# A change to a kernel

A Trainium2 kernel in raw Bass. Each change is traced through the code before it is run; then its result is given, and at the end why.

## The inputs

From the reference program:

~~~python
D_MODEL = 1024
BATCH = 1
SEQ = 256
DEPTH = 2
HEAD_DIM = 64
HEADS_A = 8
VDIM_A = 2 * HEAD_DIM
WIDTH_A = HEADS_A * VDIM_A
DILATED_GROUPS = ((128, 1), (512, 4), (2048, 16))
N_GROUPS_B = 3
HEADS_PER_GROUP_B = 4
HEADS_B = N_GROUPS_B * HEADS_PER_GROUP_B
WIDTH_B = HEADS_PER_GROUP_B * HEAD_DIM
D_FF = 4 * D_MODEL
ROPE_THETA = 500000.0
ROT_FRACTION = 4
Q_BLOCK = 128
EPS = 1e-6
NEG_INF = -1e30
Q_A_COLS = HEADS_A * 2 * HEAD_DIM
K_A_COLS = HEADS_A * 2 * HEAD_DIM
V_A_COLS = HEADS_A * VDIM_A
QKV_B_COLS = HEADS_B * HEAD_DIM
GATE_COLS = 2 * D_MODEL
IN_COLS = Q_A_COLS + K_A_COLS + V_A_COLS + 3 * QKV_B_COLS + GATE_COLS
IN_SPLITS = (
    Q_A_COLS,
    Q_A_COLS + K_A_COLS,
    Q_A_COLS + K_A_COLS + V_A_COLS,
    Q_A_COLS + K_A_COLS + V_A_COLS + QKV_B_COLS,
    Q_A_COLS + K_A_COLS + V_A_COLS + 2 * QKV_B_COLS,
    Q_A_COLS + K_A_COLS + V_A_COLS + 3 * QKV_B_COLS,
)
DEPTH_2 = 1
CTX_LEN = 256
GRID_W = 64
HY_WIDTH = 512
HY_BANDS = 16
def setup_inputs(seed=0):
    out = dict(first_inputs(seed))
    for name, value in second_inputs(seed + 1).items():
        if name != "x":
            out[name + "_2"] = value
    return out
def setup_inputs(seed=0):
    import zlib
    import numpy as np
    out = dict(_drawn_inputs(seed))
    spreads = {}
    factors = {'norm_mix_g': 6.361,
     'qk_gain_a': 8.0,
     'lambda_a': 5.119,
     'subln_g_a': 4.854,
     'qk_gain_b': 8.0,
     'gate_bias': 8.0,
     'norm2_post_2': 4.232,
     'hy_conv_b_2': 33.172,
     'hy_ffn_b1_2': 24.168,
     'hy_ffn_b2_2': 30.2,
     'hy_freq_2': 64.0,
     'rw_w_up_2': 2.823,
     'rw_ln_g_2': 50.43,
     'rw_ln_b_2': 200.0,
     'norm1_pre_2': 3.863,
     'norm1_post_2': 6.365,
     'hy_ffn_w1_2': 8.0,
     'hy_ffn_w2_2': 8.0,
     'hy_ffn_w3_2': 8.0,
     'rw_a0_2': 4.477,
     'rw_r_k_2': 2.817,
     'rw_k_k_2': 3.422}
    for name, (base, spread) in spreads.items():
        noise = np.random.default_rng([zlib.crc32(name.encode()), seed]).standard_normal(out[name].shape)
        drawn = base * np.exp(spread * noise) if base else spread * noise
        out[name] = jnp.asarray(drawn.astype(out[name].dtype))
    for name, factor in factors.items():
        out[name] = (out[name] * factor).astype(out[name].dtype)
    return out
~~~

## The kernel

This version passes the check below. Parts that the changes do not touch are left out, as marked.

~~~python
from contextlib import ExitStack
import numpy as np
import concourse.bass as bass
from concourse import mybir
F32 = mybir.dt.float32
I32 = mybir.dt.int32
ALU = mybir.AluOpType
ACT = mybir.ActivationFunctionType
AX = mybir.AxisListType
P = 128
D = 1024
KT = D // P
# ... lines 13 to 322 left out
            if lev == 4 and n == 2:
                yield "exp", n
        for ci in range(2):
            yield "W6", g, ci
        for ci in range(2):
            yield "XT6", g, ci
    yield "S0", 3, 0
    yield "BK", 3, 0
    yield "U0", 3, 0
    yield "BK", 3, 1
    yield "U", 3, 0
    yield "Y", 3, 0
    yield "S", 3, 0
    yield "S0", 3, 1
    yield "gates2", 0
    yield "U0", 3, 1
    yield "gates2", 1
    yield "U", 3, 1
    yield "gates2", 2
    yield "Y", 3, 1
    yield "S", 3, 1
    yield "gates2", 3
def heads_of_turn(turn):
    return 2 * turn, 2 * turn + 1
class Jobs:
    def __init__(self):
        self.order, self.at, self.count, self.last_job_of_chunk = [], {}, {"v": 0, "s": 0}, {}
        self.row, self.before = {}, []
        add = self.add
        for n, c in enumerate(ADA_ORDER):
            if n == 2:
                for tt in range(TT):
                    for q in range(2):
                        add(("xT", tt, q), "v")
            if n == 3:
                add(("norm", "mix", 0), "s")
            self.modulations([("ada", 0, c)])
        self.modulations([])
        for l in range(DEPTH):
# ... lines 362 to 368 stand in the diff
                    add(("va", l, c, tt), "s", [("va", l, c)] if tt else [])
                if i >= 3:
                    add(("qr", l, i - 3), "v")
                if i < 14:
                    c = i // 2
# ... lines 374 to 379 stand in the diff
                    add(("vb", l, c, tt), "s", [("vb", l, c)] if tt else [])
            for h in range(HEADS_A + 2):
                if h < HEADS_A:
                    add(("sA", l, h, 0), "s")
                    add(("sA", l, h, 1), "s")
                    add(("gates", l, h), "s", [("gates", l, h // 2)] if h % 2 else [])
                if h >= 4 and h % 2 == 0:
                    add(("on", l, h // 2 - 2), "s")
                self.modulations(side_modulations(l, h))
                if 1 <= h <= HEADS_A:
                    add(("tA", l, h - 1), "s")
                if h >= 3 and h % 2 == 1:
                    add(("oA", l, h // 2 - 1), "v")
            for turn in range(4 + 1):
                if turn < 4:
                    for half in range(2):
                        for u in heads_of_turn(turn):
                            add(("sB", l, u, half), "v")
                if turn == 0:
                    add(("on", l, 3), "s")
                if turn < 4:
                    add(("branchA", l, 2 * turn), "v")
                    add(("branchA", l, 2 * turn + 1), "v", [("wa", l, turn)])
                self.modulations(side_modulations(l, HEADS_A + 2 + 2 * turn))
                if turn >= 1:
                    for third in range(3):
                        add(("tB", l, turn - 1, third), "s")
                    add(("oB", l, turn - 1), "v")
            self.modulations([])
            for j in range(8):
                add(("branchB", l, j), "v", [("wb", l, 0)] if j == 7 else [])
            for i in range(4):
# ... lines 412 to 422 stand in the diff
                add(("down", l, j), "v", [("down", l, j)])
                for key in mlp_modulations(l, "down", j):
                    add(key, "v", [key])
    def add(self, key, engine, chunks=()):
        n = len(self.order)
        self.at[key] = (n, engine, self.count[engine])
        self.count[engine] += 1
        self.order.append(key)
        for c in chunks:
            self.last_job_of_chunk[c] = n
    def modulations(self, now):
        for name, l, c in now:
            self.add((name + "_raw", l, c), "s", [(name, l, c)])
            self.row[name, l, c] = len(self.row)
        for name, l, c in self.before:
            self.add((name, l, c), "v")
        self.before = now
    def context(self, what, n):
        if what == "cT":
            for q in range(2):
                self.add(("cT", n, q), "v")
        elif what == "norm":
            self.add(("norm", "ctx", 0), "s")
        elif what == "f3":
            for k in (2 * n, 2 * n + 1):
                self.add(("f3", k), "v")
        else:
            self.add((what, 0), "v")
    def raw(self, i):
        self.add(("rw", i), "s", [("rw", 0, i // 4)] if i % 4 == 3 or i == RW_T - 1 else [])
    def gates2(self, i):
        self.add(("gates2", i), "s", [("gates2", 0, i // 2)] if i % 2 else [])
    def second_block(self):
        add = self.add
        add(("fH", 0), "s")
        add(("norm", "lat", 0), "s")
        for m in range(1, 4):
            add(("fH", m), "s")
# ... lines 461 to 564 left out
A_QK, A_VA, A_VB, A_GATES, A_OA, A_OB, A_WORK = 0, 7168, 9216, 10752, 14848, 16896, 17920
ARENA = 25344
B_FILT, B_CT, B_FEAT, B_FWD, B_HF, B_INV = 8192, 10240, 12288, 12544, 14592, 16640
# ... lines 568 to 578 left out
def build(nc, t, out):
# ... lines 580 to 596 left out
    with ExitStack() as ctx:
        def sb(name, shape, dt=F32):
            return ctx.enter_context(nc.sbuf_tensor(name, shape, dt))
        def sem(name):
            return ctx.enter_context(nc.semaphore(name))
        ring = sb("ring", [P, SLOTS * SLOT])
        arena = sb("arena", [P, ARENA])
        xT = sb("xT", [P, KT, SEQ])
        hT = sb("hT", [P, 2, KT, SEQ])
        cst = sb("cst", [P, NCONST])
        vec = sb("vec", [P, NVEC])
        rope = sb("rope", [P, 2, SEQ])
        mod = sb("mod", [P, 48, 2])
        mod_odd = sb("mod_odd", [P, 48, 1])
        mods = (mod, mod_odd)
        amp = sb("amp", [P, 6, KT])
        lamv = sb("lamv", [P, 8])
        gains = sb("gains", [P, 8])
        stat = sb("stat", [P, 64])
        bank = [ctx.enter_context(nc.psum_tensor(f"bank{n}", [P, 512], F32)) for n in range(BANKS)]
        def ar(at, *shape, parts=slice(0, P)):
            n = int(np.prod(shape))
            v = arena[parts, at:at + n]
            if len(shape) == 1:
                return v
            names = " ".join(f"d{i}" for i in range(len(shape)))
            return v.rearrange(f"p ({names}) -> p {names}", **{f"d{i}": s for i, s in enumerate(shape) if i})
        def col(name, i=0):
            return vec[:, VEC[name][0] + i:VEC[name][0] + i + 1]
        def cols_of(name):
            return vec[:, VEC[name][0]:VEC[name][0] + VEC[name][1]]
        def const(at, n=P):
            return cst[:, at:at + n]
        eps = col("eps")
        stack = cols_of("stack")
        ident, mean64, mean1024 = const(C_IDENT), const(C_MEAN64), const(C_MEAN1024)
        lam, posi = ar(1024, 512), ar(1536, SEQ).bitcast(I32)
        def raw_row(n):
            return ar(E_RAW + 512 * (n % 4), 512)
        def down_row(q):
            return ar(E_RAW + 256 * q, 256)
        def mod_row(key):
            return ar(A_WORK + 5120 + 512 * (jobs.row[key] % 4), 512)
        def sum_row(l, c):
            return ar((A_WORK + 5120 if l == 0 else B_HF) + 512 * (c % 2), 512)
        def mod_target(name, nl, c, n):
            to, bias = (mods[nl % 2], ("ada_b", nl)) if name == "ada" else (mod, "mod_b")
            return to[:, 4 * c:4 * c + 4, 0:n], wide(cols_of(bias)[:, 4 * c:4 * c + 4], n)
        def cond(i):
            return hT[:, 1, i].rearrange("p (a b) -> p a b", b=32)
        def wide(v, n):
            return v.unsqueeze(2).to_broadcast([v.shape[0], v.shape[1], n])
        def rep(v, n):
            return v.unsqueeze(1).to_broadcast([v.shape[0], n, v.shape[1]])
        slot_loaded = [sem(f"slot_loaded{i}") for i in range(EXPERT_SLOTS + 2)]
        bank_full = sem("bank_full")
        freed = {"v": sem("freed_vector"), "s": sem("freed_scalar")}
        vectors_loaded, const_loaded = sem("vectors_loaded"), sem("const_loaded")
        small_loaded, late_loaded = sem("small_loaded"), sem("late_loaded")
        x_loaded = sem("x_loaded")
        vector_chain, scalar_chain, pool_chain = sem("vector_chain"), sem("scalar_chain"), sem("pool_chain")
        angles_ready = sem("angles_ready")
        rope_ready = sem("rope_ready")
        cond_ready = sem("cond_ready")
        lam_sums = sem("lam_sums")
        lam_exp = sem("lam_exp")
        squares_ready = sem("squares_ready")
        scaled_ready = sem("scaled_ready")
        h_ready = sem("h_ready")
        qk_squared = sem("qk_squared")
        qk_normed = sem("qk_normed")
        qk_cos = sem("qk_cos")
        qk_roped = sem("qk_roped")
        rowmax_a, weights_a = sem("rowmax_a"), sem("weights_a")
        oa_squared, oa_ready = sem("oa_squared"), sem("oa_ready")
        rowmax_b, exp_b, weights_b = sem("rowmax_b"), sem("exp_b"), sem("weights_b")
        relu_ready = sem("relu_ready")
        mod_summed = sem("mod_summed")
        gated, mix_ready = sem("gated"), sem("mix_ready")
        stored = sem("stored")
        ctx_loaded, filter_loaded, fourier_loaded = sem("ctx_loaded"), sem("filter_loaded"), sem("fourier_loaded")
        lora_loaded, router_loaded = sem("lora_loaded"), sem("router_loaded")
        pads_zeroed, conv_done = sem("pads_zeroed"), sem("conv_done")
        filter_angle, filter_sin, abs_ready = sem("filter_angle"), sem("filter_sin"), sem("abs_ready")
        z_ready, product_ready, hyena_done = sem("z_ready"), sem("product_ready"), sem("hyena_done")
        lora_mixed, value_mixed, tanh_ready = sem("lora_mixed"), sem("value_mixed"), sem("tanh_ready")
        kk_raw, kk_squared, kk_ready = sem("kk_raw"), sem("kk_squared"), sem("kk_ready")
# ... lines 684 to 783 left out
        def score_b(u):
            return ar(A_WORK + 768 * (u % 4), 768)
# ... lines 786 to 851 left out
        def second_scalar(act, chain, free, norm, shifted):
# ... lines 853 to 858 left out
            def spectrum(m):
                copy(("fH", m), ar(B_HF + 512 * m, 512))
# ... lines 861 to 1041 left out
        def second_vector(dve, chain, free, norm):
# ... lines 1043 to 1089 left out
            for q in range(2):
                zr, zi = ar(B_ZF + 512 * q, 512), ar(B_ZF + 512 * (q + 2), 512)
                hr, hi = ar(B_HF + 512 * q, 512), ar(B_HF + 512 * (q + 2), 512)
# ... lines 1093 to 1407 left out
        def second_tensor(pe, start, finish, chunk, product, four_sums, turn, columns, norm, normed, done):
# ... lines 1409 to 1444 left out
            for ct in range(CT):
                b = start(("iy", ct))
                pe.wait_ge(product_ready, 1)
                finish(product(b[:, 0:SEQ], [(ar(B_HF, 4, HY_W)[:, m, ct * P:(ct + 1) * P], ar(B_INV, 4, SEQ)[:, m])
# ... lines 1449 to 1854 left out
        def _(pool):
# ... lines 1856 to 1859 left out
            pool.dma_start(ar(A_WORK, TT, D), t["x"].rearrange("(a p) d -> p a d", p=P)).then_inc(x_loaded, 16)
            pool.wait_ge(slot_loaded[FIRST_ADA - 1], 16)
            pool.dma_start(cst[:, C_LATE:], t["consts"][:, C_LATE:]).then_inc(late_loaded, 16)
            for l in range(DEPTH):
                for i in range(14):
# ... lines 1865 to 1868 left out
                    c = ar(A_WORK + 3072 + 512 * (i % 2), 2, SEQ)
                    nc.gpsimd.tensor_tensor(c, q, rep(rope[:, 0, :], 2), ALU.mult).then_inc(qk_cos, 1)
                for j in range(8):
                    pool.wait_ge(gated, 8 * l + j + 1)
                    mix = ar(A_QK + SEQ * j, SEQ)
                    nc.gpsimd.tensor_tensor(mix, mix, ar(A_WORK + SEQ * (j % 4), SEQ), ALU.add).then_inc(mix_ready, 1)
            second_pool(pool, chain)
        @block.scalar
        def _(act):
# ... lines 1878 to 1897 left out
            def modulations(now):
                for name, l, c in now:
                    b = filled(act, (name + "_raw", l, c))
                    free(nc.scalar.activation(mod_row((name, l, c)), b[:, :], ACT.Identity), (name + "_raw", l, c))
# ... lines 1902 to 1925 left out
            for n, c in enumerate(ADA_ORDER):
# ... lines 1927 to 1929 left out
                modulations([("ada", 0, c)])
            modulations([])
            for l in range(DEPTH):
# ... lines 1933 to 1938 left out
                modulations(side_modulations(l, MIX_NORM))
                def root(i):
# ... lines 1941 to 1943 left out
                    free(nc.scalar.activation(ar(A_WORK + 1024 + 512 * (i % 2), 512), b[:, :], ACT.Sqrt, bias=eps),
# ... lines 1945 to 1949 left out
                for i in range(17):
                    if i < 14:
                        b = filled(act, ("qk", l, i))
                        nc.scalar.activation(ar(A_WORK + 512 * (i % 2), 512), b[:, :], ACT.Square).then_inc(qk_squared, 1)
# ... lines 1954 to 1971 left out
                for h in range(HEADS_A + 2):
                    if h >= 4 and h % 2 == 0:
                        square_of_oa(h // 2 - 2)
                    if h < HEADS_A:
                        for c in range(2):
                            act.wait_ge(rowmax_a, 16 * l + 2 * h + c + 1)
                            b = filled(act, ("sA", l, h, c))
                            for qt in range(TT):
                                s = 16 * (h % 2) + 4 * c + qt
                                last = nc.scalar.activation(
                                    ar(A_WORK + 1024 * (h % 2) + 512 * c + SEQ * qt, SEQ), b[:, SEQ * qt:SEQ * qt + SEQ],
# ... lines 1983 to 1985 left out
                        for j in range(2):
                            last = nc.scalar.activation(ar(A_GATES + SEQ * (2 * h + j), SEQ), b[:, SEQ * j:SEQ * j + SEQ],
# ... lines 1988 to 1991 left out
                    modulations(side_modulations(l, h))
                    if 1 <= h <= HEADS_A:
                        b = filled(act, ("tA", l, h - 1))
                        free(nc.scalar.activation(ar(A_WORK + 3072 + 512 * ((h - 1) % 4), 512), b[:, :], ACT.Identity),
                             ("tA", l, h - 1))
                for turn in range(4 + 1):
# ... lines 1998 to 2006 left out
                    modulations(side_modulations(l, HEADS_A + 2 + 2 * turn))
                    if turn >= 1:
                        for third in range(3):
                            b = filled(act, ("tB", l, turn - 1, third))
                            free(nc.scalar.activation(ar(A_WORK + 3072 + 512 * third, 512), b[:, :], ACT.Identity),
                                 ("tB", l, turn - 1, third))
                modulations([])
# ... lines 2014 to 2017 left out
                modulations(side_modulations(l, MLP_NORM))
# ... lines 2019 to 2028 left out
        def _(dve):
# ... lines 2030 to 2052 left out
            def modulations(now):
                for name, l, c in before:
                    key = (name, l, c)
                    n = 1 if name == "ada" else 2
                    to, bias = mod_target(name, l, c, n)
                    b = filled(dve, key)
                    free(v.tensor_tensor(to, b[:, 0:4 * n].rearrange("p (a b) -> p a b", b=n), bias, ALU.add), key)
                before[:] = now
# ... lines 2061 to 2114 left out
            dve.wait_ge(angles_ready, 1)
            chain(v.tensor_scalar(ar(256, SEQ), ar(0, SEQ), PI / 2, None, ALU.add))
            chain(v.tensor_scalar(ar(768, SEQ), ar(256, SEQ), PI_IN, None, ALU.is_gt))
            chain(v.scalar_tensor_tensor(out=ar(256, SEQ), in0=ar(768, SEQ), scalar=-2 * PI, in1=ar(256, SEQ),
                                         op0=ALU.mult, op1=ALU.add))
            v.tensor_scalar(ar(256, SEQ), ar(256, SEQ), PI_IN, -PI_IN, ALU.min, ALU.max).then_inc(angles_ready, 1)
            for l in range(DEPTH):
                for i in range(2):
                    a = lam[:, 256 * l + 128 * i:256 * l + 128 * i + 128]
                    chain(v.tensor_tensor(ar(768, 64), a[:, 0:64], a[:, 64:128], ALU.mult))
                    last = v.tensor_reduce(lamv[:, 4 + 2 * l + i:5 + 2 * l + i], ar(768, 64), AX.X, ALU.add)
                    if (l, i) == (DEPTH - 1, 1):
                        last.then_inc(lam_sums, 1)
                    else:
                        chain(last)
            dve.wait_ge(lam_exp, 1)
            for l in range(DEPTH):
                chain(v.tensor_tensor(gains[:, 4 + l:5 + l], lamv[:, 2 * l + 1:2 * l + 2], lamv[:, 2 * l:2 * l + 1], ALU.subtract))
                chain(v.tensor_scalar(gains[:, 4 + l:5 + l], gains[:, 4 + l:5 + l], LAM_INIT[l], None, ALU.subtract))
            for n, c in enumerate(ADA_ORDER):
                if n == 2:
                    for tt in range(TT):
                        for q in range(2):
                            b = filled(dve, ("xT", tt, q))
                            free(v.tensor_copy(xT[:, 4 * q:4 * q + 4, tt * P:tt * P + P],
                                               b[:, :].rearrange("p (a b) -> p a b", b=P)), ("xT", tt, q))
                if n == 3:
                    rs = norm("mix", 0, None, None, None)
                modulations([("ada", 0, c)])
            for l in range(DEPTH):
                def amplitude(i, g, s, last_chunk):
                    emptied(dve, ("ada", l, last_chunk))
                    chain(v.scalar_tensor_tensor(out=amp[:, i, :], in0=mods[l % 2][:, s:s + 8, 0], scalar=1.0,
                                                 in1=cols_of((g, l)), op0=ALU.add, op1=ALU.mult))
                amplitude(0, "norm_mix_g", 8, 3)
                amp_mix = lambda k: amp[:, 0, k:k + 1]
                if l:
                    norm("mix", l, xT, amp_mix, hT[:, 0])
                else:
# ... lines 2154 to 2160 stand in the diff
                    if 1 <= i <= 14:
                        j = i - 1
                        b = filled(dve, ("qk", l, j))
                        emptied(dve, ("qn", l, j))
                        rs = ar(A_WORK + 1024 + 512 * (j % 2), 512)
                        chain(v.reciprocal(rs, rs))
                        g = 0 if j < 4 else 1 if j < 8 else 2 if j < 11 else 3
                        free(v.scalar_tensor_tensor(out=ar(A_QK + 512 * j, 512), in0=b[:, :], scalar=gains[:, g:g + 1],
                                                    in1=rs,
# ... lines 2170 to 2175 stand in the diff
                        s = ar(A_WORK + 2048 + 512 * (j % 2), 512)
                        if l == 0 and j == 0:
                            dve.wait_ge(rope_ready, 2)
                        free(v.tensor_tensor(s.rearrange("p (a b) -> p a b", b=SEQ),
                                             b[:, :].rearrange("p (a b) -> p a b", b=SEQ), rep(rope[:, 1, :], 2), ALU.mult),
                             ("qr", l, j))
                        emptied(dve, ("qr", l, j))
                        dve.wait_ge(qk_cos, 14 * l + j + 1)
                        v.tensor_tensor(ar(A_QK + 512 * j, 512), s, ar(A_WORK + 3072 + 512 * (j % 2), 512),
                                        ALU.add).then_inc(qk_roped, 1)
                def weights_of_head(h):
                    emptied(dve, ("sA", l, h, 1))
                    s, r = 16 * (h % 2), 40 + 4 * (h % 2)
                    v.reciprocal(stat[:, r:r + 2], stat[:, s + 2:s + 4])
                    chain(v.reciprocal(stat[:, r + 2:r + 4], stat[:, s + 6:s + 8]))
                    chain(v.tensor_scalar(stat[:, r + 2:r + 4], stat[:, r + 2:r + 4], gains[:, 4 + l:5 + l], None, ALU.mult))
                    p = ar(A_WORK + 1024 * (h % 2), 2, TT, SEQ)
                    for qt in range(TT):
                        w = ar(A_WORK + 2048 + 512 * (h % 2) + SEQ * qt, SEQ)
                        if h >= 2:
                            filled(dve, ("tA", l, h - 2))
                        chain(v.tensor_scalar(w, p[:, 0, qt], stat[:, r + qt:r + qt + 1], None, ALU.mult))
                        v.scalar_tensor_tensor(out=w, in0=p[:, 1, qt], scalar=stat[:, r + 2 + qt:r + 3 + qt], in1=w,
                                               op0=ALU.mult, op1=ALU.add).then_inc(weights_a, 1)
                chain(v.tensor_scalar(gains[:, 6:7], col(("subln_g", l)), 1.0 - LAM_INIT[l], None, ALU.mult))
                def norm_of_oa(p2):
                    emptied(dve, ("on", l, p2))
                    o = ar(A_OA + 512 * p2, 512)
                    chain(v.reciprocal(root_oa, root_oa))
                    v.scalar_tensor_tensor(out=o, in0=o, scalar=gains[:, 6:7], in1=root_oa,
                                           op0=ALU.mult, op1=ALU.mult).then_inc(oa_ready, 1)
                for h in range(HEADS_A + 2):
                    if h < HEADS_A:
                        for c in range(2):
                            b = filled(dve, ("sA", l, h, c))
                            s = 16 * (h % 2) + 4 * c
                            v.tensor_reduce(stat[:, s:s + 2], b[:, :].rearrange("p (a b) -> p a b", b=SEQ), AX.X, ALU.max,
                                            negate=True).then_inc(rowmax_a, 1)
                    if 1 <= h <= HEADS_A:
# ... lines 2215 to 2217 left out
                    modulations(side_modulations(l, h))
# ... lines 2219 to 2222 left out
                for turn in range(4 + 1):
# ... lines 2224 to 2233 left out
                            emptied(dve, ("sB", l, u, 1))
                            v.tensor_reduce(stat[:, 32 + u % 4:33 + u % 4], score_b(u), AX.X, ALU.max, negate=True).then_inc(rowmax_b, 1)
                    if turn >= 1:
                        earlier = heads_of_turn(turn - 1)
                        at = earlier[0] % 4
                        dve.wait_ge(exp_b, 8 * l + earlier[1] + 1)
                        chain(v.reciprocal(stat[:, 48 + at:50 + at], stat[:, 36 + at:38 + at]))
                        for u in earlier:
                            v.tensor_scalar(score_b(u), score_b(u), stat[:, 48 + u % 4:49 + u % 4], None, ALU.mult).then_inc(weights_b, 1)
                    if turn == 0:
                        norm_of_oa(3)
                    if turn < 4:
                        emptied(dve, ("gates", l, HEADS_A - 1))
                        for j in (2 * turn, 2 * turn + 1):
                            b = filled(dve, ("branchA", l, j))
                            free(v.tensor_tensor(ar(A_QK + SEQ * j, SEQ), b[:, 0:SEQ], ar(A_GATES + SEQ * j, SEQ), ALU.mult),
                                 ("branchA", l, j))
                    modulations(side_modulations(l, HEADS_A + 2 + 2 * turn))
                    if turn >= 1:
                        pair, qt = divmod(turn - 1, 2)
                        b = filled(dve, ("oB", l, turn - 1))
                        free(v.tensor_copy(ar(A_OB, 2, SEQ)[:, pair, qt * P:qt * P + P], b[:, 0:P]), ("oB", l, turn - 1))
                modulations([])
                emptied(dve, ("branchA", l, 7))
                for j in range(8):
                    b = filled(dve, ("branchB", l, j))
                    if j >= 4:
                        dve.wait_ge(mix_ready, 8 * l + j - 3)
                    free(v.tensor_tensor(ar(A_WORK + SEQ * (j % 4), SEQ), b[:, 0:SEQ], ar(A_GATES + SEQ * (8 + j), SEQ), ALU.mult),
                         ("branchB", l, j))
                    emptied(dve, ("branchB", l, j))
                    dve.sem_inc(gated, 1)
                for i in range(4):
                    b = filled(dve, ("wo", l, i))
                    for j in (2 * i, 2 * i + 1):
                        last = v.scalar_tensor_tensor(out=xT[:, j], in0=b[:, SEQ * (j % 2):SEQ * (j % 2) + SEQ],
                                                      scalar=mods[l % 2][:, 16 + j, 0:1], in1=xT[:, j], op0=ALU.mult, op1=ALU.add)
                    free(last, ("wo", l, i))
# ... lines 2272 to 2278 stand in the diff
                    dve.wait_ge(relu_ready, 16 * l + i + 1)
# ... lines 2280 to 2285 stand in the diff
                    mlp_sums(l, "down", j)
                    b = filled(dve, ("down", l, j))
                    free(v.scalar_tensor_tensor(out=xT[:, j], in0=b[:, 0:SEQ], scalar=mods[l % 2][:, 40 + j, 0:1], in1=xT[:, j],
                                                op0=ALU.mult, op1=ALU.add), ("down", l, j))
                    mlp_biases(l, "down", j)
            second_vector(dve, chain, free, norm)
        @block.tensor
        def _(pe):
            done = [0]
            def start(key, ahead=0):
                n = done[0] + ahead
                assert jobs.order[n] == key, (n, jobs.order[n], key)
                if n >= BANKS:
                    emptied(pe, jobs.order[n - BANKS])
                return bank[n % BANKS]
            def finish(mm):
                mm.then_inc(bank_full, 1)
                done[0] += 1
            def chunk(key):
                n = chunk_at[key]
                pe.wait_ge(slot_loaded[slot_of(n)], 16 * loads(n))
                return slot_view(key)
            def product(out_, pairs):
                for i, (a, b) in enumerate(pairs):
                    mm = nc.tensor.matmul(out_, a, b, start=(i == 0), stop=(i == len(pairs) - 1))
                return mm
            def four_sums(out_, pairs):
                for i, (a, b) in enumerate(pairs):
                    o = out_[32 * (i % 4):32 * (i % 4) + 32]
                    mm = nc.tensor.matmul(o, a, b, start=(i < 4), stop=(i >= len(pairs) - 4))
                return mm
            def turn(out_, in_):
                return nc.tensor.transpose(out_, in_, ident[0:in_.shape[0], 0:in_.shape[0]])
            def columns(key, w, tiles, rhs, count):
                b = start(key)
                for i, j in enumerate(tiles):
                    mm = product(b[:, i * SEQ:(i + 1) * SEQ],
                                 [(w[:, k, j * P:(j + 1) * P], rhs(k)) for k in range(count)])
# ... lines 2324 to 2337 left out
            def modulations(now):
                for name, l, c in now:
                    w = chunk((name, l, c))
                    b = start((name + "_raw", l, c))
                    finish(four_sums(b[:, :], [(cond(0 if name == "ada" else 1)[:, k], w[:, k]) for k in range(KT)]))
                for name, l, c in before:
                    n = 1 if name == "ada" else 2
                    pick = stack.rearrange("p (a b) -> p a b", a=n)[:, :, 0]
                    b = start((name, l, c))
                    emptied(pe, (name + "_raw", l, c))
                    for j in range(4):
                        mm = product(b[:, n * j:n * j + n], [(mod_row((name, l, c))[:, j * P:(j + 1) * P], pick)])
                    finish(mm)
                before[:] = now
# ... lines 2352 to 2376 left out
                    b = start(("f2", 0))
                    pe.wait_ge(filter_sin, 1)
                    finish(product(b[0:64, 0:SEQ], [(ar(B_W2, 64, parts=low), ar(B_ARG + 512, SEQ, parts=low))]))
                elif what == "f3":
                    pe.wait_ge(filter_sin, 2)
                    for k in (2 * n, 2 * n + 1):
                        b = start(("f3", k))
                        finish(product(b[:, :], [(ar(B_ARG + 768, SEQ, parts=low)[:, (k % 2) * P:(k % 2 + 1) * P],
                                                  ar(B_W3, 1024, parts=low)[:, (k // 2) * 512:(k // 2 + 1) * 512])]))
                elif what == "fsum":
                    b = start(("fsum", 0))
                    pe.wait_ge(abs_ready, 2)
                    for ct in range(CT):
                        mm = product(b[:, ct:ct + 1], [(ar(B_ABS, 4, HY_W)[:, k, ct * P:(ct + 1) * P],
                                                        col("not_row0") if k == 2 else col("ones")) for k in range(4)])
                    finish(mm)
            pe.wait_ge(vectors_loaded, 16)
            pe.wait_ge(cond_ready, 3)
            for i, c in enumerate(ADA_ORDER):
                if i == 2:
                    pe.wait_ge(const_loaded, 16)
                    pe.wait_ge(x_loaded, 16)
                    for tt in range(TT):
                        for q in range(2):
                            b = start(("xT", tt, q))
                            for k in range(4):
                                mm = turn(b[:, k * P:(k + 1) * P], ar(A_WORK, TT, D)[:, tt, (4 * q + k) * P:(4 * q + k + 1) * P])
                            finish(mm)
                if i == 3:
                    norm("mix", 0)
                modulations([("ada", 0, c)])
            modulations([])
            def normed(tag, l):
                n = norm_number(tag, l)
                def rhs(k):
                    pe.wait_ge(h_ready, H_BEFORE[n] + k + 1)
                    return hT[:, 0, k]
                return rhs
            for l in range(DEPTH):
# ... lines 2416 to 2422 stand in the diff
                    b = start((name, l, c, tt))
                    finish(product(b[:, 0:w.shape[2]], [(hT[:, 0, k, tt * P:(tt + 1) * P], w[:, k, :]) for k in range(KT)]))
                def values_a(c, tt):
                    values("va", c, tt)
                for i in range(14 + 3):
                    if i >= 14:
                        values_a(*divmod(i - 14, TT))
                    if i >= 3:
                        b = start(("qr", l, i - 3))
                        pe.wait_ge(qk_normed, 14 * l + i - 2)
                        finish(product(b[:, :], [(const(C_ROT), ar(A_QK + 512 * (i - 3), 512))]))
                    if i < 14:
                        c = i // 2
                        w = chunk(("qk", l, c) if c < 4 else ("qkb", l, c - 4))
                        columns(("qk", l, i), w, (2 * (i % 2), 2 * (i % 2) + 1), h_of if i == 0 else lambda k: hT[:, 0, k], KT)
                    if 1 <= i <= 14:
# ... lines 2439 to 2444 stand in the diff
                        values("vb", c, tt)
                def mean_of_oa(p2):
                    b = start(("on", l, p2))
                    pe.wait_ge(oa_squared, 4 * l + p2 + 1)
                    finish(product(b[:, :], [(const(C_MEAN128), square_oa)]))
                pe.wait_ge(qk_roped, 14 * (l + 1))
                for h in range(HEADS_A + 2):
                    if h < HEADS_A:
                        banks = [start(("sA", l, h, c), c) for c in range(2)]
                        for qt in range(TT):
                            mms = []
                            for c in range(2):
                                q = ar(A_QK + SEQ * h, SEQ, parts=slice(64 * c, 64 * c + 64))
                                k = ar(A_QK + SEQ * (8 + h), SEQ, parts=slice(64 * c, 64 * c + 64))
                                mms.append(product(banks[c][:, qt * SEQ:(qt + 1) * SEQ], [(q[:, qt * P:qt * P + P], k)]))
                        for mm in mms:
                            finish(mm)
                        w = chunk(("gates", l, h // 2))
                        columns(("gates", l, h), w, (2 * (h % 2), 2 * (h % 2) + 1), lambda k: hT[:, 0, k], KT)
                    if h >= 4 and h % 2 == 0:
                        mean_of_oa(h // 2 - 2)
                    modulations(side_modulations(l, h))
                    if 1 <= h <= HEADS_A:
                        g = h - 1
                        b = start(("tA", l, g))
                        pe.wait_ge(weights_a, 16 * l + 2 * g + 2)
                        for kt in range(TT):
                            for qt in range(TT):
                                w = ar(A_WORK + 2048 + 512 * (g % 2) + SEQ * qt + P * kt, P)
                                mm = turn(b[:, kt * SEQ + qt * P:kt * SEQ + qt * P + P], w)
                        finish(mm)
                    if h >= 3 and h % 2 == 1:
                        p2 = h // 2 - 1
                        b = start(("oA", l, p2))
                        emptied(pe, ("tA", l, 2 * p2 + 1))
                        for i in range(2):
                            g = 2 * p2 + i
                            mm = product(b[:, i * SEQ:(i + 1) * SEQ],
                                         [(ar(A_VA, TT, D)[:, kt, g * P:(g + 1) * P],
                                           ar(A_WORK + 3072 + 512 * (g % 4), TT, SEQ)[:, kt]) for kt in range(TT)])
# ... lines 2485 to 2513 left out
                def outputs_of_pair(n_turn):
# ... lines 2515 to 2519 left out
                        for i, (n, kb) in enumerate(blocks[4 * third:4 * third + 4]):
                            mm = turn(b[:, i * P:(i + 1) * P], score_b(heads_of_turn(n_turn)[n])[:, kb * P:(kb + 1) * P])
                        finish(mm)
                    b = start(("oB", l, n_turn))
                    emptied(pe, ("tB", l, n_turn, 2))
                    for kb in range(6):
                        for n in range(2):
                            at = (kb // 2) * 256 + (2 * pair + n) * 64
                            mm = nc.tensor.matmul(b[64 * n:64 * n + 64, 0:P], ar(A_VB, TT, 768)[:, kb % 2, at:at + 64],
                                                  ar(A_WORK + 3072, 2, 6, P)[:, n, kb], start=(kb == 0), stop=(kb == 5))
                    finish(mm)
                for turn_b in range(4 + 1):
                    if turn_b < 4:
                        scores_of_pair(turn_b)
                    if turn_b == 0:
                        mean_of_oa(3)
                    if turn_b < 4:
                        branch_of_pair(turn_b)
                    modulations(side_modulations(l, HEADS_A + 2 + 2 * turn_b))
                    if turn_b >= 1:
                        outputs_of_pair(turn_b - 1)
                modulations([])
                emptied(pe, ("oB", l, 3))
                wb = chunk(("wb", l, 0))
                for j in range(8):
                    b = start(("branchB", l, j))
                    finish(product(b[:, 0:SEQ], [(wb[:, k, j * P:(j + 1) * P], ar(A_OB, 2, SEQ)[:, k]) for k in range(2)]))
                pe.wait_ge(mix_ready, 8 * (l + 1))
                for i in range(4):
                    w = chunk(("wo", l, i // 2))
                    b = start(("wo", l, i))
                    for j in range(2):
                        if j and i >= 2:
                            mean_of_squares("mlp", l, range(2) if i == 2 else range(2, 4))
                        o = 2 * (i % 2) + j
                        mm = product(b[:, j * SEQ:(j + 1) * SEQ],
                                     [(w[:, k, o * P:(o + 1) * P], ar(A_QK, 8, SEQ)[:, k]) for k in range(KT)])
                    finish(mm)
# ... lines 2558 to 2569 stand in the diff
                for j in range(8):
                    w = chunk(("down", l, j))
                    columns(("down", l, j), w, (0,), lambda k: ar(A_QK, 32, SEQ)[:, k], 32)
                    if j in (5, 6, 7):
                        mean_of_squares("mix" if l + 1 < DEPTH else "lat", l + 1 if l + 1 < DEPTH else 0, range(2 * j - 10, 2 * j - 8))
                    mlp_columns(l, "down", j)
            second_tensor(pe, start, finish, chunk, product, four_sums, turn, columns, norm, normed, done)
H_BEFORE = [8 * i for i in range(len(NORMS))]
WHOLE_SQUARES = [("mix", 0), ("ctx", 0)]
SQUARES_BEFORE = [sum(2 if m in WHOLE_SQUARES else 4 for m in NORMS[:i]) for i in range(len(NORMS))]
SCALED_BEFORE = H_BEFORE
def work_of(tag):
    return {"ctx": B_WORK, "lat": B_STAGE, "moe": E_WORK}.get(tag, A_WORK)
def host_arrays(i):
    def up(a):
        return np.ascontiguousarray(np.asarray(a))
    v = np.zeros((P, NVEC), np.float32)
    def put(name, a, rows=P):
        at, n = VEC[name]
        a = np.asarray(a).reshape(n, rows).T
        v[:rows, at:at + n] = a
    for l in range(DEPTH):
        put(("norm_mix_g", l), i["norm_mix_g"][l])
        put(("norm_mlp_g", l), i["norm_mlp_g"][l])
        put(("ada_b", l), i["ada_b"][l])
        put(("gate_bias", l), i["gate_bias"][l])
        put(("subln_g", l), i["subln_g_a"][l])
        for g, name in (("a", "qk_gain_a"), ("b", "qk_gain_b")):
            for n, q in enumerate("qk"):
                one = np.asarray(i[name])[l, n]
                put((f"gain_{g}_{q}", l), np.concatenate([one, one]))
    for name, a in (("c", i["c"]), ("c_lat", i["c_2"]), ("c_ctx", i["c_ctx_2"]), ("mod_b", i["mod_b_2"]),
                    ("norm1_pre", i["norm1_pre_2"]), ("norm1_post", i["norm1_post_2"]), ("norm2_pre", i["norm2_pre_2"]),
                    ("norm2_post", i["norm2_post_2"]), ("conv_b", i["hy_conv_b_2"]), ("hy_bias", i["hy_bias_2"]),
                    ("w0", i["rw_w0_2"]), ("a0", i["rw_a0_2"]), ("k_k", i["rw_k_k_2"]), ("k_a", i["rw_k_a_2"]),
                    ("r_k", i["rw_r_k_2"]), ("ln_g", i["rw_ln_g_2"]), ("ln_b", i["rw_ln_b_2"])):
        put(name, a)
    for n in range(3):
        put(f"conv_w{n}", np.asarray(i["hy_conv_w_2"])[0, n])
# ... lines 2609 to 2651 left out
~~~

## The check

Each version is built for the chip and then run in the instruction-level simulator with its race detector on. The run must end, and the outputs must be finite and agree with the reference within bounds. A version can fail by a data race, a semaphore race, a deadlock, NaN or inf, wrong values, a read of memory that it has not written, or a refusal by the build. The simulator fills memory that was never written with NaN and refuses most reads of bytes that still belong to an earlier tile.

## Change 1, to the kernel above

~~~diff
--- before.py
+++ after.py
@@ -362,7 +362,6 @@
             if l:
                 add(("norm", "mix", l), "s")
             self.modulations(side_modulations(l, MIX_NORM))
-            self.modulations([])
             for i in range(14 + 3):
                 if i >= 14:
                     c, tt = divmod(i - 14, TT)
@@ -374,6 +373,8 @@
                     add(("qk", l, i), "v", [("qk", l, c) if c < 4 else ("qkb", l, c - 4)] if i % 2 else [])
                 if 1 <= i <= 14:
                     add(("qn", l, i - 1), "s")
+                if i == 0:
+                    self.modulations([])
             add(("va", l, 1, 1), "s", [("va", l, 1)])
             for c in range(2):
                 for tt in range(TT):
@@ -412,11 +413,12 @@
                 add(("wo", l, i), "v", [("wo", l, i // 2)] if i % 2 else [])
             add(("norm", "mlp", l), "s")
             self.modulations(side_modulations(l, MLP_NORM))
-            self.modulations([])
             for i in range(16):
                 add(("up", l, i), "v", [("up", l, i // 2)] if i % 2 else [])
                 for key in mlp_modulations(l, "up", i):
                     add(key, "v", [key])
+                if i == 0:
+                    self.modulations([])
                 for step in context_steps(l, i):
                     self.context(*step)
             for j in range(8):
@@ -2154,7 +2156,6 @@
                     scaled(xT, amp_mix, rs, hT[:, 0])
                     modulations([])
                 modulations(side_modulations(l, MIX_NORM))
-                modulations([])
                 for i, (g, f) in enumerate((("gain_a_q", 0.125), ("gain_a_k", 1.0), ("gain_b_q", 0.125), ("gain_b_k", 1.0))):
                     chain(v.tensor_scalar(gains[:, i:i + 1], col((g, l)), f, None, ALU.mult))
                 for i in range(14 + 3):
@@ -2170,6 +2171,8 @@
                                                     op0=ALU.mult, op1=ALU.mult), ("qk", l, j))
                         emptied(dve, ("qk", l, j))
                         dve.sem_inc(qk_normed, 1)
+                    if i == 1:
+                        modulations([])
                     if i >= 3:
                         j = i - 3
                         b = filled(dve, ("qr", l, j))
@@ -2272,7 +2275,6 @@
                 amplitude(1, "norm_mlp_g", 32, 11)
                 norm("mlp", l, xT, lambda k: amp[:, 1, k:k + 1], hT[:, 0])
                 modulations(side_modulations(l, MLP_NORM))
-                modulations([])
                 for i in range(16):
                     mlp_sums(l, "up", i)
                     b = filled(dve, ("up", l, i))
@@ -2280,6 +2282,8 @@
                     r = ar(A_QK + 512 * i, 512)
                     free(v.tensor_tensor(r, r, b[:, :], ALU.mult), ("up", l, i))
                     mlp_biases(l, "up", i)
+                    if i == 0:
+                        modulations([])
                     for step in context_steps(l, i):
                         context(*step)
                 for j in range(8):
@@ -2416,7 +2420,6 @@
                 if l:
                     norm("mix", l)
                 modulations(side_modulations(l, MIX_NORM))
-                modulations([])
                 h_of = normed("mix", l)
                 def values(name, c, tt):
                     w = chunk((name, l, c))
@@ -2439,6 +2442,8 @@
                         b = start(("qn", l, i - 1))
                         pe.wait_ge(qk_squared, 14 * l + i)
                         finish(product(b[:, :], [(mean64, ar(A_WORK + 512 * ((i - 1) % 2), 512))]))
+                    if i == 0:
+                        modulations([])
                 values_a(1, 1)
                 for c in range(2):
                     for tt in range(TT):
@@ -2558,12 +2563,13 @@
                 mean_of_squares("mlp", l, range(4, 6))
                 norm("mlp", l)
                 modulations(side_modulations(l, MLP_NORM))
-                modulations([])
                 h_of = normed("mlp", l)
                 for i in range(16):
                     w = chunk(("up", l, i // 2))
                     columns(("up", l, i), w, (2 * (i % 2), 2 * (i % 2) + 1), h_of if i == 0 else lambda k: hT[:, 0, k], KT)
                     mlp_columns(l, "up", i)
+                    if i == 0:
+                        modulations([])
                     for step in context_steps(l, i):
                         context(*step)
                 emptied(pe, ("up", l, 15))
~~~

### Trace

1. Hunks in order.
- Jobs, mix part: the flush `self.modulations([])` moves from before the 17-trip loop to the end of trip i = 0.
- Jobs, MLP part: the flush moves to trip i = 0 of the `up` loop, after `mlp_modulations` and before `context_steps`.
- Vector, mix: the flush moves to trip i = 1, after the `qk` 0 block.
- Vector, MLP: the flush moves to trip 0, after `mlp_biases`.
- Tensor, mix: the flush moves to the end of trip 0.
- Tensor, MLP: the flush moves to trip 0, after `mlp_columns`.
- Touched: bank numbering, `bank_full`, `freed["v"]`, `mod_row` (A_WORK+5120 up to A_WORK+7168), `mod` and `mod_odd`. No new buffer or operand appears.

2. Does the tensor engine's mix order match the job list? `start` asserts `jobs.order[n] == key`. The job list now gives raw rows, `qk` 0, flushed keys, `qk` 1, `qn` 0, `qk` 2, `qn` 1, then at i = 3 `qr` 0, `qk` 3, `qn` 2. The tensor queue does `columns(("qk", l, 0))`, skips `qn` at i = 0, then flushes; trip 1 does `qk` 1 and `qn` 0. Trip 16 has only `va` and `qr` 13, unaffected. The orders are equal, so the assertion holds.

3. Does Vector free in the same order? A key's count in `freed["v"]` is its rank among "v" jobs. The new ranks are `qk` 0, flushed keys, `qk` 1. On Vector, trip 0 does no job; trip 1 frees `("qk", l, 0)`, then the flush frees its keys; trip 2 frees `qk` 1; trip 3 frees `qk` 2 and then `qr` 0. The job list has `qk` 2 before `qr` 0 as well. The ranks agree, so no wait is met by another job's increment.

4. Can the mix part deadlock? Vector waits `emptied(dve, ("qn", l, 0))` before freeing `qk` 0, and the flush now sits behind it. For `qn` 0 the tensor queue must pass the flush and `qk` 1. The flush waits `emptied(pe, raw)`; Scalar frees raw rows in `modulations(side_modulations(l, MIX_NORM))`, ahead of its `Square` of `qk` 0. With k flushed keys, `qn` 0 is k+2 jobs after `qk` 0. If BANKS is 8 (the specification's bank count; the constant is in left-out lines), its bank does not need `qk` 0 freed while k is at most 5. The four mod rows rotating per batch suggest k no greater than 4. No cycle follows from the printed lines.

5. Does Scalar need a matching move? Its `modulations` acts on raw rows only, so an empty list does nothing. Raw jobs keep their places relative to `qn`, `va` and `norm` among "s" jobs. Its unchanged code is consistent.

6. Are the mod rows intact when the delayed mix flush reads them? Scalar writes A_WORK+5120 onwards. Trip 0 and later trips of the mix loop write A_WORK+0..1023 (squares), 1024..2047 (roots), 2048..3071 (Vector products) and 3072..4095 (Pool cosines). All end below 5120. The next raw write comes no earlier than the head loop at h = 0; it waits `bank_full` of a job the tensor queue runs after the flush, and matmuls complete in program order by the Trainium skill's page "TensorE: Matmul & The Clock Gate". The reads are complete by then.

7. Does anyone use the flushed values between the old and the new place? In trips 0 and 1 Vector reads `gains`, `rs` and bank data, not `mods`. The next reader of `mods[l % 2]` is the `wo` scaling, then `amplitude(1, "norm_mlp_g", 32, 11)`, which waits `emptied` on chunk 11. The flush is far ahead of both. In the MLP part the `down` loop reads columns 40..47, whose chunks 10 and 11 are subject to ADA ordering already checked by `amplitude`; the values flushed in `up` trip 0 precede `down` too.

8. MLP order: the job list gives `up` 0, `mlp_modulations(l, "up", 0)`, flush, `context_steps`. The tensor queue gives `columns`, `mlp_columns`, flush, `context`; Vector gives `up` 0 freed, `mlp_biases`, flush, `context`. Trips 1 and 15 are as before. These agree, on the reading that `mlp_biases` frees the MLP keys of the trip.

9. Can the MLP flush deadlock? Vector waits `relu_ready` of 16·l+1 before freeing `up` 0. Scalar produces it from `up` 0, which the tensor queue fills before the flush. The flush's own wait is on raw rows Scalar has freed before `up` 0. No cycle.

10. Are mod rows safe in the MLP part? `sum_row` for l = 0 is A_WORK+5120+512·(c % 2), the same bytes as mod rows 0 and 1. Formerly Vector passed `filled` of the flushed keys before `mlp_sums(l, "up", 0)`; now `mlp_sums(0, "up", 0)` runs first. If that call writes a sum row, it could overwrite a mod row that the tensor flush still has to read. For l = 1 `sum_row` starts at 14592 and ends at 15616, away from 23040 and up. For trip 1 and later at l = 0, Vector has already waited on the flush's `bank_full`. So the whole question is whether trip 0 has MLP modulations at l = 0 and whether the rows coincide. The bodies of `mlp_sums` and `mlp_modulations` are left out; nothing printed shows such a write.

11. `up` results go to A_QK+512·i, at most 8192, below A_WORK = 17920. Scalar may write `up` 0's result before the tensor flush, in disjoint bytes. The context code's own buffers are in left-out lines; its jobs follow the flush in both queues.

12. Weighing. Job ranks, bank reuse and free counts agree on the queues, and the delayed mix reads are closed by region arithmetic. The riskiest new access is the tensor read of `mod_row` after `mlp_sums(0, "up", 0)`. No printed line closes it: safety there needs an empty trip 0 or differing rows. A fault there would be a race, or wrong values. The printed lines establish no failure, so the forecast is a pass with that reservation.

Verdict before the run: it passes the check (chance of passing: 66 in 100).

### Result

The version failed with a data race.

~~~text
RaceCondition: Single-core race (core 0)
WRITE(arena) without proper synchronization with prior op WRITE(arena) which is DVE instruction #272, but this WRITE is only synchronized with DVE instructions through #271.
Prior Instruction I-2782 : DVE TensorScalarPtr wait:S[slot_loaded3]>=160 out=[dt.float32@arena_set+23040:[[25344, 128], [1, 512]]] in=[dt.float32@ring_set+12288:[[16384, 128], [1, 512]], dt.float32@hT_set+2048:[[4096, 128], [1, 1]]] op0=AluOpType.mult reverse0=False op1=AluOpType.bypass reverse1=False apply_transpose=False is_tensor_scalar_addr=False is_scalar_tensor_tensor=False is_tensor_tensor_scan=False negate_second_output=False  update:S[vector_chain]++1
Current Instruction I-995 : ACT Activation wait:S[bank_full]>=179 out=[dt.float32@arena_set+23040:[[25344, 128], [1, 512]]] in=[dt.float32@bank2_set:[[512, 128], [1, 512]], 0, 1, 0] func=ActivationFunctionType.Identity  update:S[freed_scalar]++1
~~~

## Trying a fix

Step 10 found it: DVE #272 is likely the trip-0 `mlp_sums` at `sum_row` 23040, and ACT I-995 the raw copy into mod row 0 there. The moved Vector flush no longer separates them. Disjoint rows cure it; waiting for the later flush first could deadlock with `mlp_columns`.

~~~diff
--- before.py
+++ after.py
@@ -641,5 +641,5 @@
             return ar(A_WORK + 5120 + 512 * (jobs.row[key] % 4), 512)
         def sum_row(l, c):
-            return ar((A_WORK + 5120 if l == 0 else B_HF) + 512 * (c % 2), 512)
+            return ar(B_HF + 512 * (c % 2), 512)
         def mod_target(name, nl, c, n):
             to, bias = (mods[nl % 2], ("ada_b", nl)) if name == "ada" else (mod, "mod_b")
~~~

The sums of both layers now occupy 14592 to 15616, apart from the mod rows at 23040 to 25088. In layer 0 those bytes held gates and attention outputs, whose last readers Vector has awaited through `branchA` and `branchB`. Layer 1 rewrites them after the tensor engine has read the sums. The remaining risk is left-out code using these bytes in layer 0, or a layer-1 context write that meets the delayed mod-row read; a pass is likelier. Chance of passing: 80 in 100.

The patched version passed the check.

The run confirms that separate sum rows remove the race with the delayed flush kept. The body of `mlp_sums` is left out, but the patch moved only layer 0's `sum_row`, so DVE #272 wrote a sum row; the trip is 0, since Vector passes the flush's `filled` before every later sum. The run also shows that nothing simulated conflicts over 14592 to 15616; the patched version was not run on a chip. The patch cures the fault: it adds no wait and gives up no part of the change. That `branchA` reads the old attention outputs there rests on left-out lines. No hunk was tested alone.

## Why change 1 failed

Writes by two engines to the same bytes need a semaphore path between them: the Trainium skill's "Trainium Architecture — The Big Picture" says engines run in parallel and synchronise only through semaphores. Before the change that path ran from Scalar's raw write through the tensor engine's `emptied` to Vector's `filled` in the flush. After it, `mlp_sums(0, "up", 0)` stands ahead of that `filled`, and the message reports no other path. A chip would be exposed too: whichever write lands second can corrupt a sum or a raw row still to be read.

The trace in hindsight. Step 10 is where it went wrong; it found the overlap, not, as the section on the fix has it, the race. It found that `sum_row` for layer 0 covers mod rows 0 and 1, and that Vector formerly passed `filled` first. It then closed with "nothing printed shows such a write" and asked only about the tensor engine's read, not about Scalar's write of the raw row. The name `sum_row`, its `l == 0` arm and the call `mlp_sums(l, "up", i)` ahead of the moved flush already pointed to the write.

Step 12 repeats the slip of step 10: it ranks the tensor engine's read of `mod_row` as the riskiest new access, while the run faulted on the Vector and Scalar writes. The read hazard raised in step 10 rests on the same overlap and is gone from the patched version; no run reported it separately.

To carry over. When a call containing a cross-engine wait is moved later, list every read and write it now follows. Compare the addresses of each write with all writes and reads the wait used to cover, and those of each read with the writes, including another engine's write two links back. An overlap is a fault only where no other wait still orders the two the same way round as before.
